# A change to a kernel

A Trainium2 kernel in raw Bass. Each change is traced through the code before it is run; then its result is given, and at the end why.

## The inputs

From the reference program:

~~~python
D_MODEL = 1024
BATCH = 1
SEQ = 256
DEPTH = 1
DEC_BATCH = 8
DEC_SEQ = 8
PAST_LEN = 2048
PAGE_SIZE = 128
D_CONF = D_MODEL
CONF_KERNEL = 31
D_SSM = D_MODEL
SSM_HEAD_DIM = 64
SSM_HEADS = D_SSM // SSM_HEAD_DIM
SSM_GROUPS = 2
SSM_HPG = SSM_HEADS // SSM_GROUPS
SSM_STATE = 128
SSM_CONV = 4
SSD_CHUNK = 128
XBC_DIM = D_SSM + 2 * SSM_GROUPS * SSM_STATE
D_MIX = D_CONF + D_SSM
IN_COLS = 2 * D_CONF + D_SSM + XBC_DIM + SSM_HEADS
MOE_GROUPS = 4
EXPERTS_PER_GROUP = 8
N_EXPERTS = MOE_GROUPS * EXPERTS_PER_GROUP
TOP_K_INNER = 2
D_EXPERT = D_MODEL // 2
EPS = 1e-6
kernel_name = 'hymba_conformer_ssd_hmoe_step'
~~~

The reference program's inputs, by name, type and shape:

~~~text
x_prompt: float32 [1, 256, 1024]
x_sample: float32 [8, 8, 1024]
state_conf_conv: float32 [1, 8, 30, 1024]
state_ssm_conv: float32 [1, 8, 3, 1536]
state_ssm: float32 [1, 8, 16, 64, 128]
ln_mix: float32 [1, 1024]
w_in: float32 [1, 1024, 4624]
conf_dw_w: float32 [1, 31, 1024]
conf_dw_b: float32 [1, 1024]
conf_ln_g: float32 [1, 1024]
conf_ln_b: float32 [1, 1024]
ssm_conv_w: float32 [1, 4, 1536]
ssm_conv_b: float32 [1, 1536]
ssm_dt_bias: float32 [1, 16]
ssm_a_log: float32 [1, 16]
ssm_d: float32 [1, 16]
ssm_norm_g: float32 [1, 1024]
w_out: float32 [1, 2048, 1024]
ln_ffn: float32 [1, 1024]
router_group_w: float32 [1, 1024, 4]
router_group_b: float32 [1, 4]
router_expert_w: float32 [1, 4, 1024, 8]
router_expert_b: float32 [1, 4, 8]
expert_w_gate: float32 [1, 32, 1024, 512]
expert_w_up: float32 [1, 32, 1024, 512]
expert_w_down: float32 [1, 32, 512, 1024]
ln_final: float32 [1024]
~~~

## The kernel

This version passes the check below. Parts that the changes do not touch are left out, as marked.

~~~python
from contextlib import ExitStack
import concourse.bass as bass
from concourse import mybir
ALU = mybir.AluOpType
ACT = mybir.ActivationFunctionType
AX = mybir.AxisListType
F32 = mybir.dt.float32
I32 = mybir.dt.int32
P = 128
D = 1024
KD = D // P
TP = 256
NB, TB = 8, 8
TS = NB * TB
T = TP + TS
TILES = [(0, 128), (128, 128), (256, 64)]
NC = D // P
KW = 31
HIST = KW - 1
SW = 4
SH = SW - 1
H, HD, NS, G = 16, 64, 128, 2
XBC = D + 2 * G * NS
XC_N = XBC // P
C_UA, C_UB, C_Z, C_X, C_DT = 0, D, 2 * D, 3 * D, 3 * D + XBC
SEQ_W = HIST + TB
U_W = HIST + TP + NB * SEQ_W
XSEQ_W = SH + TB
X_W = SH + TP + NB * XSEQ_W
# ... lines 30 to 32 left out
CAP = 64
# ... lines 34 to 42 left out
    for i in range(NE // 2):
        units += [(m, 2 * i + j) for j in range(2) for m in range(2)]
        if i:
            units += [(2, 2 * i - 2), (2, 2 * i - 1)]
    return units + [(2, NE - 2), (2, NE - 1)]
# ... lines 48 to 53 stand in the diff
        own = range(4 * half, 4 * half + 4)
        jobs += [(("in", "b", c), "act") for c in own]
        if half == 0:
            jobs += [(("par",), "act"), (("spar",), "act")]
            jobs += [(("cst", h, q), "act") for h in range(2) for q in range(2)]
        jobs += [(("in", "a", c), "act") for c in own]
    jobs += [(("in", "dt", 0), "act")]
    for c in range(XC_N):
        jobs += [(("in", "x", c), "act")]
        if c == 0:
            jobs += [(("dtT",), "act")]
        if c == 1:
            jobs += [(("ut", q), "act") for q in range(2)] + [(("us", q), "act") for q in range(2)]
    def z(c):
        return [(("in", "z", c), "act")]
    def scan_a(r):
        own = [(("xT", r, q), "dve") for q in range(2)] + [(("bc", r), "dve"), (("ac", r), "act")]
        return own + [(("seg", r, q), "act") for q in range(4)]
# ... lines 72 to 86 stand in the diff
        jobs += [(("sts", c, q), "dve") for q in range(2)]
    jobs += [((name,), "act") for name in ("rms4", "rms14", "rms", "rms1")]
    for c in range(2, NC):
        jobs += [(("sts", c, q), "dve") for q in range(2)]
    jobs += [(("out", 0, q), "dve") for q in range(2)] + [(("out", 1, 0), "dve")]
    jobs += [(("h2", 0, q), "dve") for q in range(2)] + [(("out", 1, 1), "dve")]
    jobs += [(("h2", 1, q), "dve") for q in range(2)] + [(("outs",), "dve")]
    jobs += [(("lg",), "dve")] + [(("h2", 2, q), "dve") for q in range(2)]
    jobs += [(("lg2",), "dve"), (("rank",), "dve"), (("first",), "dve"), (("slots",), "dve")]
    return jobs
JOBS = bank_jobs()
J = {name: n for n, (name, _) in enumerate(JOBS)}
# ... lines 99 to 112 stand in the diff
            b = k
        if name in own:
            k = own[name]
        else:
            b = (b + 1) % (6 if n < N_CONV else 8)
            while held.get(b, 0) > n:
# ... lines 119 to 121 left out
        prev.append(last.get(k))
# ... lines 123 to 125 left out
def moe_jobs():
    tokens = lambda i: [("tokens", (i, h), "xgt", 2 * i + h + 1) for h in range(2)]
    down = lambda i: [("down", 2 * i + j, "yo", 2 * i + j + 1) for j in range(2)]
    jobs = tokens(0)
    for i in range(NE // 2):
        jobs += [("gate", 2 * i + j, "hid", 2 * i + j + 1) for j in range(2)]
        jobs += tokens(i + 1) if i + 1 < NE // 2 else []
        jobs += down(i - 1) if i else []
        jobs += [("hidden", i, "hidt", i + 1)]
    return jobs + down(NE // 2 - 1)
MOE_JOBS = moe_jobs()
M = {(kind, at): n for n, (kind, at, _, _) in enumerate(MOE_JOBS)}
RANK = {}
for _who in ("act", "dve"):
    for _i, _n in enumerate([n for n, (_, who) in enumerate(JOBS) if who == _who]):
        RANK[_n] = _i
def build(nc, A, O):
    hn_dram = nc.dram_tensor("hn_scratch", (T, D), F32).ap()
    with ExitStack() as ctx:
# ... lines 145 to 147 left out
        def S(name):
            if name not in sems:
                sems[name] = ctx.enter_context(nc.semaphore("s_" + name))
            return sems[name]
        bank = [ctx.enter_context(nc.psum_tensor(f"bank{i}", [P, 512], F32)) for i in range(8)]
# ... lines 153 to 156 left out
        ra = sb("region_a", [P, NC * U_W + KD * T])
# ... lines 158 to 160 left out
        vv, yt = (vy[:, NC * T * i:NC * T * i + NC * T].rearrange("p (c t) -> p c t", c=NC) for i in range(2))
# ... lines 162 to 165 left out
        ident = sb("ident", [P, P])
        masks = sb("masks", [P, 5 * P])
        tri, later, before, ones = (masks[:, P * i:P * i + P] for i in range(4))
        trib, laterb = (masks[:, 4 * P + TS * i:4 * P + TS * i + TS] for i in range(2))
        bmask = sb("bmask", [P, NB])
        bmask4 = sb("bmask4", [P, NB // 2])
        par = sb("par", [P, NC, N_PAR])
        spar = sb("spar", [P, XC_N, SW + 1])
# ... lines 174 to 178 left out
        ssq = sb("ssq", [P, 8])
# ... lines 180 to 185 left out
        u = ra[:, 0:NC * U_W].rearrange("p (c t) -> p c t", c=NC)
        u_seq = u[:, :, HIST + TP:].rearrange("p c (b w) -> p c b w", b=NB)
        ht = ra[:, NC * U_W:].rearrange("p (k t) -> p k t", k=KD)
        xb = rb[:, :].rearrange("p (c t) -> p c t", c=XC_N)
        xb_seq = xb[:, :, SH + TP:].rearrange("p c (b w) -> p c b w", b=NB)
        pst, sst, sstate = yf[0:N_PAR, 0:D], zf[0:SW + 1, 0:XBC], vf[0:NB * SH, 0:XBC]
# ... lines 192 to 194 left out
        usc = vv[:, :, TP:T]
        tmp = xtf[:, 0:XC_N * TS]
        xs_rows = xtf[0:TS, 768:768 + XBC]
        wdt = xtf[:, 2304:2304 + KD * H].rearrange("p (k h) -> p k h", k=KD)
        ut_rows, us_rows = xcf[0:HIST, 0:D], xcf[0:TS, D:2 * D]
        xtail_rows = yf[0:SH, 0:XBC]
        dtr = yf[0:H, 1600:1600 + T + TS]
# ... lines 202 to 204 left out
        bt = [xtf[:, 2816:3072], rb[:, 3072:3328]]
        bt2 = rb[:, 3584:3712]
        cbm2 = rb[:, 3712:3776]
        cbm = [xs[:, 4 * r:4 * r + 4, :].rearrange("p c t -> p (c t)").rearrange("p (g i) -> p g i", g=G)
               for r in range(2)]
# ... lines 210 to 216 stand in the diff
        xw2 = xtf[:, 2304:2816]
        cm = ring[:, 4, 2 * D:2 * D + G * 576].rearrange("p (g x) -> p g x", g=G)
        eb = ring[:, 0, 0:D].rearrange("p (c i) -> p c i", c=NC)
        hp = ring[:, 0, D:2 * D].rearrange("p (c n) -> p c n", c=NC)
        hpt = ring[:, 0, 2 * D:3 * D].rearrange("p (c n) -> p c n", c=NC)
        xcs = ring[:, 0, 3 * D + T:3 * D + T + 5 * P]
        lnr = ring[:, 0, 3 * D:3 * D + T]
        dtk2, dta2, eat, dte2 = (dt2[:, i, :] for i in range(4))
# ... lines 225 to 231 stand in the diff
        hn = vy[:, 0:3 * D].rearrange("p (r d) -> p r d", r=3)
        xgt = zf[:, 0:D].rearrange("p (k s) -> p k s", k=KD)
        xgt_more = zf[:, 0:512].rearrange("p (k s) -> p k s", k=KD)
        hidt = xcx[:, 4096:4608].rearrange("p (k s) -> p k s", k=4)
        hidt_more = xcx[:, 4096:4352].rearrange("p (k s) -> p k s", k=4)
        own_half = [slice(CAP * b, CAP * b + CAP) for b in range(2)]
        sil = [ra[own_half[b], UNIT:UNIT + 512] for b in range(2)]
        hid = [ra[own_half[b], UNIT + 512:UNIT + 1024] for b in range(2)]
        yo = zf[:, D:2 * D]
# ... lines 241 to 243 left out
        gfin, gfin_few = ra[:, 0:D], ra[:, D:D + 512]
# ... lines 245 to 247 left out
        def moe(n):
            at[0] += n
            assert at[0] <= NC * U_W + KD * T
            return ra[:, at[0] - n:at[0]]
        r3 = lambda t: t.rearrange("p (r n) -> p r n", r=3)
        lg = r3(moe(3 * 36))
# ... lines 254 to 292 left out
        def bc(ap, shape):
            return ap.to_broadcast(shape)
# ... lines 295 to 298 left out
        def wait_apart(eng, sem, value):
            eng.wait_ge(S("ident"), 1)
            eng.wait_ge(sem, value)
        filled = S("filled")
        free = {"act": S("act_read"), "dve": S("dve_read")}
        def take(pe, *name):
            n = J[name]
            if PREV[n] is not None:
                pe.wait_ge(free[JOBS[PREV[n]][1]], RANK[PREV[n]] + 1)
            return bank[BANK[n]]
        def got(eng, *name):
            eng.wait_ge(filled, J[name] + 1)
            return bank[BANK[J[name]]]
# ... lines 312 to 314 left out
        def after_read(eng, *name):
            eng.wait_ge(*read_of(name))
# ... lines 317 to 341 left out
        def _(sp_):
# ... lines 343 to 353 left out
            def slot_free(n):
                if n >= R:
                    old = UNITS[n - R]
                    if old == "o3":
                        sp_.wait_ge(filled, J[("outs",)] + 1)
                    elif old[0] == "o":
                        sp_.wait_ge(S("wo_used"), int(old[1]) + 1)
                    else:
                        sp_.wait_ge(filled, J[last[old]] + 1)
            def load_unit(n):
# ... lines 364 to 366 left out
                else:
                    c0 = col[kind] + 512 * i
# ... lines 369 to 388 left out
            def load_states(half):
                slot_free(N_MIX + half)
                for c in range(4 * half, 4 * half + 4):
                    sp_.dma_start(h0[c], pair(A["state_ssm"], c)).then_inc(S(f"h0_in{half}"), 16)
            load_states(0)
            sp_.wait_ge(filled, J[("seg", 1, 3)] + 1)
# ... lines 395 to 399 left out
            sp_.wait_ge(filled, J[("yos",)] + 1)
            load_unit(n_o0 + 1)
            sp_.wait_ge(S("v_norm"), 1)
# ... lines 403 to 413 left out
            sp_.wait_ge(filled, J[("sts", NC - 1, 1)] + 1)
# ... lines 415 to 422 left out
            sp_.wait_ge(filled, J[("lg2",)] + 1)
# ... lines 424 to 467 left out
            sp_.dma_start(few[:, 0:512], y_few[0:TS, :]).then_inc(S("y_out"), 16)
# ... lines 469 to 471 left out
        def _(pool):
            own = [0]
            def link(ins):
                own[0] += 1
                ins.then_inc(S("pool_own"), 1)
                pool.wait_ge(S("pool_own"), own[0])
            pool.memset(rst[:, :], 1.0)
            link(pool.memset(ssq[:, :], 0.0))
            pool.memset(ssq[:, 7:8], EPS).then_inc(S("eps"), 1)
# ... lines 481 to 488 left out
            sel(ident[:, :], [[-1, P]], ALU.not_equal, 1.0, 0, 1).then_inc(S("ident"), 1)
# ... lines 490 to 514 left out
            def tap(k):
# ... lines 516 to 522 left out
                pool.wait_ge(filled, J[("us", 1)] + 1)
# ... lines 524 to 535 left out
            pool.wait_ge(filled, J[("in", "x", 3)] + 1)
            link(pool.memset(cm, 0.0))
            pool.wait_ge(S("dta"), 1)
            pool.tensor_tensor(smask2, bc(laterb[:, :].unsqueeze(1), [P, H // G, TS]),
                               bc(dta2.unsqueeze(2), [P, H // G, TS]), ALU.mult).then_inc(S("smask2"), 1)
            pool.wait_ge(filled, J[("in", "x", 7)] + 1)
            for r in range(2):
                pool.tensor_tensor(smask[r], bc(later[:, :].unsqueeze(1), [P, H, P]),
                                   bc(dta[:, r, :].unsqueeze(2), [P, H, P]), ALU.mult).then_inc(S("smask"), 1)
            after_read(pool, "in", "x", XC_N - 1)
            pool.tensor_copy(xb_seq[:, :, :, SH:], xs[:, :, :].rearrange("p c (b t) -> p c b t", b=NB))                .then_inc(S("xs_moved"), 1)
# ... lines 547 to 560 left out
            for r in range(2):
                pool.wait_ge(S("dte"), r + 1)
                after_read(pool, "xT", r, 1)
                pool.tensor_tensor(xw[r].rearrange("p (h c) -> p h c", h=H),
                                   xdt[r].rearrange("p (h c) -> p h c", h=H),
                                   bc(dte[:, r, :].unsqueeze(2), [P, H, HD]), ALU.mult).then_inc(S("xw"), 1)
                if r == 0:
                    pool.wait_ge(S("xact_s"), 1)
                    diag = cm.rearrange("p g (b w) -> p g b w", w=TB * NB + TB)[:, :, :, 0:TB]
                    pool.tensor_copy(diag, xc[:, NC + G:NC + 2 * G, TP:T].rearrange("p g (b t) -> p g b t", b=NB))\
                        .then_inc(S("cm"), 1)
# ... lines 572 to 591 left out
            pool.wait_ge(filled, J[("outs",)] + 1)
# ... lines 593 to 625 left out
        def _(pe):
            pe.wait_ge(S("ident"), 1)
# ... lines 628 to 644 left out
            def parameters_T():
# ... lines 646 to 656 left out
                for h in range(2):
                    for q in range(2):
                        pt = take(pe, "cst", h, q)
                        for c in range(4):
                            cc = 4 * q + c
                            ins = pe.transpose(pt[:, 120 * c:120 * c + 120], cstate[h][:, P * cc:P * cc + P],
                                               ident[0:120, 0:120])
                        ins.then_inc(filled, 1)
            for half in range(2):
                for c in range(4 * half, 4 * half + 4):
                    project(("in", "b", c), f"ub{half}", c % 4)
                if half == 0:
                    parameters_T()
                for c in range(4 * half, 4 * half + 4):
                    project(("in", "a", c), f"ua{half}", c % 4)
            pe.wait_ge(S("wdt_in"), 16)
            project(("in", "dt", 0), None, 0)
            for c in range(XC_N):
                project(("in", "x", c), f"x{c // 4}", c % 4)
                if c == 0:
                    after_read(pe, "in", "dt", 0)
                    pt = take(pe, "dtT")
                    for r in range(2):
                        pe.transpose(pt[:, H * r:H * r + H], dtr[:, P * r:P * r + P], ident[0:H, 0:H])
                    ins = pe.transpose(pt[:, 2 * H:3 * H], dtr[:, TP:TP + P], ident[0:H, 0:H])
                    ins.then_inc(filled, 1)
                if c == 1:
                    pe.wait_ge(S("glu"), NC)
                    for q in range(2):
                        pt = take(pe, "ut", q)
                        for k in range(4):
                            ins = pe.transpose(pt[0:HIST, P * k:P * k + P], u[:, 4 * q + k, TP:TP + HIST],
                                               ident[:, :])
                        ins.then_inc(filled, 1)
                    for q in range(2):
                        pt = take(pe, "us", q)
                        for k in range(4):
                            ins = pe.transpose(pt[0:TS, P * k:P * k + P], usc[:, 4 * q + k, :], ident[:, :])
                        ins.then_inc(filled, 1)
            def chunk_sums(name, chunks):
                pt = take(pe, name)
                for i, chunk in enumerate(chunks):
                    j = 32 * (i % 4)
                    ins = pe.matmul(pt[j:j + 32, 0:T], ones[:, 0:32], chunk, start=i < 4, stop=i >= len(chunks) - 4)
                ins.then_inc(filled, 1)
            def total(name, quarters):
                after_read(pe, name + "4")
                pe.matmul(take(pe, name)[:, 0:T], ones[:, :], quarters, start=True, stop=True).then_inc(filled, 1)
            def z_tile(c):
                project(("in", "z", c), f"z{c // 4}", c % 4)
# ... lines 707 to 716 stand in the diff
                for g in range(G):
                    ins = pe.matmul(pt[:, 256 + P * g:256 + P * g + P], xc[:, NC + g, tt], xc[:, NC + G + g, tt],
                                    start=True, stop=True)
                ins.then_inc(filled, 1)
                pe.wait_ge(S("dta"), 1)
                pt = take(pe, "ac", r)
                pe.matmul(pt[:, 0:H], later[:, :], dta[:, r, :], start=True, stop=True).then_inc(filled, 1)
                pe.wait_ge(S("smask"), r + 1)
                for q in range(4):
                    pt = take(pe, "seg", r, q)
                    for k in range(4):
                        ins = pe.matmul(pt[:, P * k:P * k + P], smask[r][:, 4 * q + k, :], tri[:, :],
                                        start=True, stop=True)
                    ins.then_inc(filled, 1)
            def scan_b(r):
                pe.wait_ge(S("mdone"), r + 1)
                for q in range(2):
                    pt = take(pe, "yd", r, q)
# ... lines 735 to 742 left out
                for q in range(2):
                    pt = take(pe, "st", r, q)
# ... lines 745 to 749 left out
            half = lambda g: slice(TS * g, TS * g + TS)
            tt2 = slice(TP, T)
            def scan_sample():
                pe.wait_ge(S("xact_s"), 1)
                pt = take(pe, "xT2")
                for k in range(4):
                    ins = pe.transpose(pt[:, P * k:P * k + P], xcs[:, P * k:P * k + P], ident[:, :])
                ins.then_inc(filled, 1)
                pt = take(pe, "bc2")
                pe.transpose(pt[:, 0:P], xcs[:, 4 * P:5 * P], ident[:, :])
                for g in range(G):
                    ins = pe.matmul(pt[half(g), P:P + TS], xc[:, NC + g, tt2], xc[:, NC + G + g, tt2],
                                    start=True, stop=True)
                ins.then_inc(filled, 1)
                pt = take(pe, "ac2")
                for g in range(G):
                    pe.matmul(pt[half(g), 0:8], trib[half(g), :], dta2[half(g), :], start=True, stop=True)
                    ins = pe.matmul(pt[half(g), 8:16], laterb[half(g), :], dta2[half(g), :], start=True, stop=True)
                ins.then_inc(filled, 1)
                pe.wait_ge(S("smask2"), 1)
                pt = take(pe, "seg2")
                for k in range(8):
                    for g in range(G):
                        ins = pe.matmul(pt[half(g), TS * k:TS * k + TS], smask2[half(g), k, :], trib[half(g), :],
                                        start=True, stop=True)
                ins.then_inc(filled, 1)
                for g in range(G):
                    pt = take(pe, "eb2", g)
                    for k in range(8):
                        ins = pe.matmul(pt[64 * (k % 2):64 * (k % 2) + 64, NB * (k // 2):NB * (k // 2) + NB],
                                        bc(dta2[half(g), k:k + 1], [TS, HD]), bmask[half(g), :],
                                        start=True, stop=True)
                    ins.then_inc(filled, 1)
            z_tile(0)
            z_tile(1)
            after_read(pe, "in", "x", XC_N - 1)
            for q in range(3):
                pt = take(pe, "xtail", q)
                for k in range(4):
                    ins = pe.transpose(pt[0:SH, P * k:P * k + P], xb[:, 4 * q + k, TP:TP + SH], ident[:, :])
                ins.then_inc(filled, 1)
            for q in range(3):
                pt = take(pe, "xs", q)
                for k in range(4):
                    ins = pe.transpose(pt[0:TS, P * k:P * k + P], xs[:, 4 * q + k, :], ident[:, :])
                ins.then_inc(filled, 1)
            z_tile(2)
            pe.wait_ge(S("conv"), NC)
            pe.wait_ge(S("conv_s"), 1)
            chunk_sums("mean4", [vv[:, c, :] for c in range(NC)])
            z_tile(3)
# ... lines 801 to 809 stand in the diff
                for k in range(4):
                    for hh in range(2):
                        hd = 2 * (4 * q + k) + hh
# ... lines 813 to 818 stand in the diff
            after_read(pe, "st", 0, 1)
            for q in range(2):
                pt = take(pe, "hpT", q)
# ... lines 822 to 829 stand in the diff
                for k in range(4):
# ... lines 831 to 837 stand in the diff
                pt = take(pe, "yds", g)
                for k in range(8):
                    ins = pe.matmul(pt[64 * (k % 2):64 * (k % 2) + 64, TS * (k // 2):TS * (k // 2) + TS],
                                    xdt2[half(g), HD * k:HD * k + HD], seg2[half(g), k, :], start=True, stop=True)
# ... lines 842 to 844 left out
            pe.wait_ge(S("cm"), 1)
            yos = take(pe, "yos")
            def states_T(b):
                for q in range(2):
                    pt = take(pe, "h0T", b, q)
# ... lines 850 to 869 stand in the diff
                pe.wait_ge(S("bm"), 1)
                for q in range(2):
                    rows = slice(TS * g + 32 * q, TS * g + 32 * q + 32)
                    pt = take(pe, "sts", c, q)
                    pe.matmul(pt[:, :].rearrange("p (b n) -> p b n", b=4), xw2[rows, P * (c % 4):P * (c % 4) + P],
                              bm[rows, :, :], start=True, stop=True).then_inc(filled, 1)
            ob = [take(pe, "out", r, q) for r in range(2) for q in range(2)] + [take(pe, "outs")]
            def out_rows(c, r, q):
                w = landed(pe, f"o{c // 4}").rearrange("p (c n) -> p c n", c=4)[:, c % 4, 512 * q:512 * q + 512]
                mix = vv[:, c, toks(r)] if c < NC else yt[:, c - NC, toks(r)]
# ... lines 880 to 887 stand in the diff
                    for q in range(2):
# ... lines 889 to 894 stand in the diff
                    pe.wait_ge(S("ysq"), 1)
                    chunk_sums("rms4", [sq[:, k, :] for k in range(4)])
                    chunk_sums("rms14", [sq[:, 4 + k, :] for k in range(4)])
                if c == 3:
                    total("rms", rs[:, 0, :])
                    total("rms1", rs[:, 1, :])
# ... lines 901 to 907 left out
            def h2_T(r):
                n = TILES[r][1]
                pe.wait_ge(S("x2"), r + 1)
                for q in range(2):
                    pt = take(pe, "h2", r, q)
                    for k in range(4):
                        ins = pe.transpose(pt[:, P * k:P * k + n], xt[0:n, r, 4 * q + k:D:KD], ident[0:n, 0:n])
                    ins.then_inc(filled, 1)
            def logits(pt, r):
                t0, n = TILES[r]
                after_read(pe, "h2", r, 1)
# ... lines 919 to 928 left out
            pt = take(pe, "lg")
# ... lines 930 to 934 left out
            logits(take(pe, "lg2"), 2).then_inc(filled, 1)
# ... lines 936 to 973 left out
            slot_values(take(pe, "slots")).then_inc(filled, 1)
# ... lines 975 to 1013 left out
            def down_half(to, x, wd, q):
                for k in range(4):
                    for h in range(2):
                        c0 = D * k + 512 * q + 256 * h
# ... lines 1018 to 1034 left out
            def combine_most(i):
                pe.wait_ge(S("places"), i + 1)
                pe.wait_ge(S("yo"), 2 * i + 2)
# ... lines 1038 to 1070 left out
            with pe.If(over > CAP):
                pe.wait_ge(S("yo"), NE)
# ... lines 1073 to 1091 left out
            pe.wait_ge(S("yo"), NE - 1)
# ... lines 1093 to 1095 left out
            pe.wait_ge(S("yo"), NE)
# ... lines 1097 to 1101 left out
        def _(act):
# ... lines 1103 to 1108 left out
            act.activation(rst[:, 0:3], ssq[:, 0:3], ACT.Sqrt, scale=1.0 / D, bias=ssq[:, 7:8]).then_inc(S("rt"), 1)
# ... lines 1110 to 1139 left out
            for half in range(2):
# ... lines 1141 to 1145 left out
                for c in range(4 * half, 4 * half + 4):
# ... lines 1147 to 1149 left out
                    act.activation(uac[c % 2], pt[:, 0:T], ACT.Copy).then_inc(free["act"], 1)
# ... lines 1151 to 1153 left out
            act.activation(dtr[:, T:T + TS], pt[0:H, TP:T], ACT.Copy).then_inc(free["act"], 1)
# ... lines 1155 to 1157 left out
            for c in range(XC_N):
                pt = got(act, "in", "x", c)
                act.activation(xb[:, c, SH:SH + TP], pt[:, 0:TP], ACT.Copy)
                act.activation(xs[:, c, :], pt[:, TP:T], ACT.Copy).then_inc(free["act"], 1)
# ... lines 1162 to 1166 left out
                if c == 3:
# ... lines 1168 to 1170 left out
                    act.activation(sp[:, 1, :], sp[:, 0, :], ACT.Exp, scale=-1.0).then_inc(S("dt_exp"), 1)
                if c == 1:
# ... lines 1173 to 1176 left out
                    after_read(act, "us", 1)
# ... lines 1178 to 1181 left out
            def z_tile(c, func):
                act.activation(zz[:, c, :], got(act, "in", "z", c)[:, 0:T], func).then_inc(free["act"], 1)
            c4 = lambda t: t[:, :].rearrange("p (c i) -> p c i", c=4)
            def scan_a(r):
                act.activation(dte[:, r, :], got(act, "ac", r)[:, 0:H], ACT.Exp).then_inc(free["act"], 1)
                after_read(act, "ac", r)
                act.sem_inc(S("dte"), 1)
                for q in range(4):
                    act.activation(seg[r][:, 4 * q:4 * q + 4, :], c4(got(act, "seg", r, q)), ACT.Exp)\
                        .then_inc(free["act"], 1)
            def quarters(name, dst):
                act.activation(dst, got(act, name)[:, 0:T], ACT.Copy, scale=1.0 / 32).then_inc(free["act"], 1)
            z_tile(0, ACT.Silu)
            z_tile(1, ACT.Silu)
# ... lines 1196 to 1200 left out
            after_read(act, "xs", 2)
            act.dma_start(O["new_ssm_conv_prompt"][0, 0], xtail_rows).then_inc(S("x_out"), 16)
            for t in range(SH):
                act.dma_start(O["new_ssm_conv_sample"][0, :, t, :], xs_rows[TB - SH + t:TS:TB, :])\
                    .then_inc(S("x_out"), 16)
            z_tile(2, ACT.Silu)
            quarters("mean4", lnr)
            act.wait_ge(S("xconv_s"), 1)
            act.activation(xcs[:, 0:4 * P].rearrange("p (k g t) -> p k g t", k=4, g=G),
                           xc[:, 0:NC, TP:T].rearrange("p (g k) t -> p k g t", g=G), ACT.Silu)
            act.activation(xcs[:, 4 * P:5 * P].rearrange("p (g t) -> p g t", g=G), xc[:, NC:NC + G, TP:T], ACT.Silu)\
# ... lines 1212 to 1231 stand in the diff
            for q in range(2):
                act.activation(hp[:, 4 * q:4 * q + 4, :], c4(got(act, "st", 0, q)), ACT.Copy).then_inc(free["act"], 1)
            pt = got(act, "ac2")
            act.activation(eat, pt[:, 0:8], ACT.Exp)
            act.activation(dte2, pt[:, 8:16], ACT.Exp).then_inc(free["act"], 1)
            act.activation(seg2, got(act, "seg2")[:, :].rearrange("p (h i) -> p h i", h=8), ACT.Exp)\
                .then_inc(free["act"], 1)
            for g in range(G):
# ... lines 1240 to 1264 stand in the diff
            quarters("rms14", rs[:, 1, :])
            for g, name in enumerate(("rms", "rms1")):
                pt = got(act, name)
                act.activation(rs[:, g, :], pt[:, 0:T], ACT.Sqrt, scale=1.0 / (D // G), bias=ssq[:, 7:8])\
                    .then_inc(free["act"], 1)
            def square2(r):
                n = TILES[r][1]
                act.wait_ge(S("x2"), r + 1)
                act.activation(zf[0:n, 0:D], xt[0:n, r, :], ACT.Square, accum_out=ssq[0:n, r:r + 1])\
                    .then_inc(S("sq2"), 1)
                act.wait_ge(S("sq2"), r + 1)
                act.activation(rst[:, r:r + 1], ssq[:, r:r + 1], ACT.Sqrt, scale=1.0 / D, bias=ssq[:, 7:8])\
                    .then_inc(S("rt2"), 1)
            def normed(r):
                n = TILES[r][1]
                act.wait_ge(S("rinv"), r + 1)
                act.activation(hn[0:n, r, :], xt[0:n, r, :], ACT.Copy, scale=rst[0:n, 3 + r:4 + r])\
                    .then_inc(S("hn"), 1)
            for r, (t0, n) in enumerate(TILES):
# ... lines 1284 to 1291 left out
            def silu(e):
# ... lines 1293 to 1295 left out
                act.activation(sil[b], job_bank("gate", e)[0:CAP, :], ACT.Silu).then_inc(S("sil"), 1)
            def rows_back(e):
                act.wait_ge(S("dn_done"), e + 1)
                pt = job_bank("down", e)
                for q in range(2):
                    ins = act.activation(yo[own_half[e % 2], 512 * q:512 * q + 512],
                                         pt[CAP * q:CAP * q + CAP, :], ACT.Copy)
                ins.then_inc(S("yo"), 1)
# ... lines 1304 to 1314 left out
            with act.If(over > CAP):
                with act.Fori(0, MAXPASS - 1) as q:
                    with act.Fori(0, NE) as e:
                        n = q * NE + e
                        act.wait_ge(S("sl_gu"), n + 1)
                        act.activation(sil[0], b_gu[0:CAP, :], ACT.Silu).then_inc(S("sl_sil"), 1)
# ... lines 1321 to 1324 left out
            def square3(m, i, to):
                act.wait_ge(S("summed"), i + 1)
                act.activation(junk, acc[m][:, :], ACT.Square, accum_out=to).then_inc(S("sq3"), 1)
                act.wait_ge(S("sq3"), i + 1)
            def part(to, of, rows):
                act.activation(to, of, ACT.Identity, scale=1.0 / D, bias=ssq[rows, 7:8]).then_inc(S("part3"), 1)
            def root(to, of, rest, n):
                act.wait_ge(S("part3"), n)
                act.activation(to, of, ACT.Sqrt, scale=1.0 / D, bias=rest).then_inc(S("rt3"), 1)
# ... lines 1334 to 1351 left out
        def _(dve):
            own = [0]
            def link(ins):
                own[0] += 1
                ins.then_inc(S("dve_own"), 1)
                dve.wait_ge(S("dve_own"), own[0])
# ... lines 1358 to 1366 left out
            for r, (t0, n) in enumerate(TILES):
                for q in range(2):
                    pt = got(dve, "xt", r, q)
                    v = pt[:, :].rearrange("p (k t) -> p k t", k=4)[:, :, 0:n]
                    tt_(ht[:, 4 * q:4 * q + 4, toks(r)], v,
                        bc(lnmix[:, 4 * q:4 * q + 4].unsqueeze(2), [P, 4, n]), ALU.mult).then_inc(free["dve"], 1)
            def conv(src, dst, w, bias_row, taps, chunks, ready, sem, step, between=None):
                n = 0
                for c0 in range(0, chunks, 2):
# ... lines 1376 to 1378 left out
                    for k in range(taps):
                        for c in (c0, c0 + 1):
# ... lines 1381 to 1386 left out
                            else:
                                dve.wait_ge(step, n if k == taps - 1 and c > c0 else n - 1)
# ... lines 1389 to 1395 left out
            def softplus(c0):
# ... lines 1397 to 1416 left out
                link(stt(dta[:, :, :], dtk[:, :, :], -1.0, bc(alog[:, :].unsqueeze(1), [P, 3, H]),
                         ALU.mult, ALU.mult))
                for dst, src in ((dtk2, dtk), (dta2, dta)):
                    for g in range(G):
                        rows = slice(TS * g, TS * g + TS)
                        ins = dve.tensor_copy(dst[rows, :], src[rows, 2, 8 * g:8 * g + 8])
                ins.then_inc(S("dta"), 1)
            after_read(dve, "par")
            conv(u, vv, par, R_DWB, KW, NC, lambda c: dve.wait_ge(S("glu"), c + 1), S("conv"), S("tap"), softplus)
            dve.wait_ge(S("u_out"), 16 * (1 + NB))
            dve.wait_ge(S("conv"), NC)
            conv(xb, xc, spar, SW, SW, XC_N, lambda c: after_read(dve, "in", "x", c), S("xconv"), S("xtap"))
            pt = got(dve, "mean")
            stt(vv[:, :, :], bc(pt[:, 0:T].unsqueeze(1), [P, NC, T]), -1.0 / D, vv[:, :, :], ALU.mult, ALU.add)\
                .then_inc(free["dve"], 1)
            after_read(dve, "mean")
            dve.sem_inc(S("v_mean"), 1)
            c4 = lambda t: t[:, :].rearrange("p (c i) -> p c i", c=4)
            def scan_in(r):
                for q in range(2):
                    pt = got(dve, "xT", r, q)
                    tt_(xdt[r][:, 512 * q:512 * q + 512].rearrange("p (h c) -> p h c", h=8),
                        pt[:, :].rearrange("p (h c) -> p h c", h=8),
                        bc(dtk[:, r, 8 * q:8 * q + 8].unsqueeze(2), [P, 8, HD]), ALU.mult).then_inc(free["dve"], 1)
                pt = got(dve, "bc", r)
                dve.tensor_copy(bt[r], pt[:, 0:G * NS])
                tt_(cbm[r], pt[:, 256:512].rearrange("p (g i) -> p g i", g=G),
                    bc(tri[:, :].unsqueeze(1), [P, G, P]), ALU.mult).then_inc(free["dve"], 1)
            def scan_mul(r):
                after_read(dve, "bc", r)
                for q in range(4):
                    after_read(dve, "seg", r, q)
                    v = seg[r][:, 4 * q:4 * q + 4, :]
                    ins = tt_(v, v, bc(cbm[r][:, q // 2:q // 2 + 1, :], [P, 4, P]), ALU.mult)
                ins.then_inc(S("mdone"), 1)
            dve.wait_ge(S("xs_moved"), 1)
            scan_in(0)
            scan_mul(0)
# ... lines 1455 to 1460 stand in the diff
            pt = got(dve, "bc2")
            dve.tensor_copy(bt2, pt[:, 0:P])
            tt_(cbm2, pt[:, P:P + TS], trib[:, :], ALU.mult).then_inc(free["dve"], 1)
            after_read(dve, "bc2")
            after_read(dve, "seg2")
            tt_(seg2, seg2, bc(cbm2.unsqueeze(1), [P, 8, TS]), ALU.mult).then_inc(S("mdone"), 1)
            after_read(dve, "ac2")
# ... lines 1468 to 1476 stand in the diff
                    .then_inc(free["dve"], 1)
            after_read(dve, "yo", 1)
            for q in range(2):
                v = yt[:, 4 * q:4 * q + 4, toks(1)]
                tt_(v, v, c4(got(dve, "yd", 1, q)), ALU.add).then_inc(free["dve"], 1)
            for q in range(2):
                pt = got(dve, "st", 1, q)
                for k in range(4):
                    c = 4 * q + k
                    ins = stt(hp[:, c, :], hp[:, c, :], eb[:, c, P - 1:P], pt[:, P * k:P * k + P], ALU.mult, ALU.add)
                ins.then_inc(free["dve"], 1)
            after_read(dve, "st", 1, 1)
            dve.sem_inc(S("hp_done"), 1)
            for g in range(G):
# ... lines 1491 to 1501 stand in the diff
            pt = got(dve, "yoT")
            v = yt[:, :, TP:T].rearrange("p (g k) t -> p g k t", g=G)
            tt_(v, v, pt[:, :].rearrange("p (k g t) -> p g k t", k=4, g=G), ALU.add).then_inc(free["dve"], 1)
            after_read(dve, "yoT")
            def state_update(c):
                for q in range(2):
                    pt = got(dve, "sts", c, q)
# ... lines 1509 to 1513 left out
                after_read(dve, "sts", c, 1)
                dve.sem_inc(S("h0_new"), 1)
            for c in range(NC):
                ins = stt(yt[:, c, :], xc[:, c, :], dsk[:, c:c + 1], yt[:, c, :], ALU.mult, ALU.add)
            link(ins)
            dve.wait_ge(S("z_done"), 1)
            tt_(yt[:, :, :], yt[:, :, :], zz[:, :, :], ALU.mult).then_inc(S("gated"), 1)
            after_read(dve, "eb2", 1)
            for c in range(2):
                state_update(c)
            for g, name in enumerate(("rms", "rms1")):
                after_read(dve, name)
                link(dve.reciprocal(rs[:, g, :], rs[:, g, :]))
                for k in range(4):
                    c = 4 * g + k
                    ins = stt(yt[:, c, :], yt[:, c, :], par[:, c, R_NG:R_NG + 1], rs[:, g, :], ALU.mult, ALU.mult)
# ... lines 1530 to 1533 left out
            def out_add(r, halves):
# ... lines 1535 to 1538 left out
                if q == 1:
                    after_read(dve, "out", r, 1)
# ... lines 1541 to 1549 left out
            def h2_gain(r):
                n = TILES[r][1]
                for q in range(2):
                    pt = got(dve, "h2", r, q)
                    v = pt[:, :].rearrange("p (k t) -> p k t", k=4)[:, :, 0:n]
                    tt_(h2t[:, 4 * q:4 * q + 4, toks(r)], v,
                        bc(lnffn[:, 4 * q:4 * q + 4].unsqueeze(2), [P, 4, n]), ALU.mult).then_inc(free["dve"], 1)
            def inverse(r):
                dve.wait_ge(S("rt2"), r + 1)
                dve.reciprocal(rst[:, 3 + r:4 + r], rst[:, r:r + 1]).then_inc(S("rinv"), 1)
# ... lines 1560 to 1584 left out
            def wide(n, w):
# ... lines 1586 to 1594 left out
            tt_(sg4, groups, wide(M_SSUM, NG), ALU.subtract).then_inc(S("g_in"), 1)
# ... lines 1596 to 1624 left out
            tt_(first.rearrange("p u (j s) -> p u j s", j=2), bc(slotno.unsqueeze(1).unsqueeze(1), [P, 3, 2, CAP]),
                bc(first_at.unsqueeze(3), [P, 3, 2, CAP]), ALU.is_equal).then_inc(S("first"), 1)
            dve.tensor_copy(cnt, pt[:, 3 * NE:4 * NE])
            tt_(tee, ee, bc(r3(pt[:, 0:3 * NE]).unsqueeze(1), [P, 2, 3, NE]), ALU.mult).then_inc(free["dve"], 1)
# ... lines 1629 to 1645 left out
            def pair_values(pt):
                for j in range(2):
                    rows = slice(CAP * j, CAP * j + CAP)
# ... lines 1649 to 1651 left out
            def pair_indices(pt):
                for j in range(2):
                    rows = slice(CAP * j, CAP * j + CAP)
# ... lines 1655 to 1659 left out
            def tokens(i, h):
                dve.wait_ge(S("xg_T"), 2 * i + h + 1)
                src = job_bank("tokens", (i, h))
                tt_(xgt[:, 4 * h:4 * h + 4, :], src[:, :].rearrange("p (k s) -> p k s", k=4),
                    bc(lnffn[:, 4 * h:4 * h + 4].unsqueeze(2), [P, 4, P]), ALU.mult).then_inc(S("xgt"), 1)
# ... lines 1665 to 1692 left out
            ins.then_inc(S("yo"), 1)
# ... lines 1694 to 1696 left out
            half_back(job_bank("hidden", NE // 2 - 1), 1).then_inc(S("yo"), 1)
# ... lines 1698 to 1745 left out
    arrays, ins, outs = {}, {}, {}
# ... lines 1747 to 1749 left out
        ins[name] = nc.dram_tensor(f"in_{name}", a.shape, mybir.dt.from_np(a.dtype), kind="ExternalInput").ap()
# ... lines 1751 to 1755 left out
~~~

## The check

Each version is built for the chip and then run in the instruction-level simulator with its race detector on. The run must end, and the outputs must be finite and agree with the reference within bounds. A version can fail by a data race, a semaphore race, a deadlock, NaN or inf, wrong values, a read of memory that it has not written, or a refusal by the build. The simulator fills memory that was never written with NaN and refuses most reads of bytes that still belong to an earlier tile.

## Change 1, to the kernel above

~~~diff
--- before.py
+++ after.py
@@ -48,6 +48,7 @@
 EXPERT = expert_units()
 E_AT = {unit: j for j, unit in enumerate(EXPERT)}
 R_DWB, R_LNG, R_LNB, R_NG, N_PAR = KW, KW + 1, KW + 2, KW + 3, KW + 4
+STATE_ORDER = [b + NB // 2 * j for b in range(NB // 2) for j in range(2)]
 def bank_jobs():
     jobs = [(("xt", r, q), "dve") for r in range(3) for q in range(2)]
     for half in range(2):
@@ -72,15 +73,15 @@
     jobs += z(0) + z(1)
     jobs += [(("xtail", q), "act") for q in range(3)] + [(("xs", q), "act") for q in range(3)]
     jobs += z(2) + [(("mean4",), "act")] + z(3) + [(("mean",), "dve")] + z(4) + z(5)
-    jobs += scan_a(0) + z(6) + scan_a(1) + [(("eb", q), "act") for q in range(2)] + z(7)
+    jobs += scan_a(0) + z(6) + [(("var4",), "act")] + scan_a(1) + [(("eb", q), "act") for q in range(2)]
+    jobs += [(("var",), "act")] + z(7)
     jobs += [((kind, 0, q), "act") for kind in ("yd", "st") for q in range(2)]
     jobs += [(("xT2",), "dve"), (("bc2",), "dve"), (("ac2",), "act"), (("seg2",), "act")]
     jobs += [(("eb2", g), "act") for g in range(G)]
-    jobs += [(("hpT", q), "act") for q in range(2)] + [(("var4",), "act")] + [(("yo", q), "dve") for q in range(2)]
-    jobs += [(("var",), "act")]
+    jobs += [(("hpT", q), "act") for q in range(2)] + [(("yo", q), "dve") for q in range(2)]
     jobs += [((kind, 1, q), "dve") for kind in ("yd", "st") for q in range(2)]
     jobs += [(("yds", g), "dve") for g in range(G)]
-    for b in range(NB):
+    for b in STATE_ORDER:
         jobs += [(("h0T", b, 0), "act"), (("h0T", b, 1), "dve")]
     jobs += [(("yos",), "dve"), (("yoT",), "dve")]
     for c in range(2):
@@ -99,14 +100,15 @@
 N_CONV = J[("xT", 0, 0)]
 OUT_JOBS = [("out", r, q) for r in range(2) for q in range(2)] + [("outs",)]
 def bank_table():
-    aside = {J[("h0T", 0, 0)]: [("yos",)], J[("sts", 0, 0)]: OUT_JOBS, J[("h2", 0, 0)]: [("lg",)]}
+    fixed = {("yos",): 2}
+    aside = {J[("h0T", 0, 0)]: [("yos",)], J[("yoT",)]: OUT_JOBS, J[("h2", 0, 0)]: [("lg",)]}
     until = {name: J[name] + 1 for name in (("yos",), ("lg",))}
     until.update({name: len(JOBS) for name in OUT_JOBS})
     banks, prev, last, held, own = [], [], {}, {}, {}
     b = -1
     for n, (name, _) in enumerate(JOBS):
         for wide in aside.get(n, []):
-            k = 3 + OUT_JOBS.index(wide) if wide in OUT_JOBS else (b + 1) % 8
+            k = 3 + OUT_JOBS.index(wide) if wide in OUT_JOBS else fixed.get(wide, (b + 1) % 8)
             while held.get(k, 0) > n:
                 k = (k + 1) % 8
             own[wide], held[k] = k, until[wide]
@@ -210,7 +212,7 @@
         seg = [ra[:, H * P * r:H * P * r + H * P].rearrange("p (h i) -> p h i", h=H) for r in range(2)]
         seg2 = ra[:, 4096:4608].rearrange("p (h i) -> p h i", h=H // G)
         yob = ra[:, 4096:4608]
-        h0t = [ra[:, D * i:D * i + D] for i in range(2)]
+        h0t = [ra[:, D * i:D * i + D] for i in range(4)]
         smask = [ring[:, 5, H * P * r:H * P * r + H * P].rearrange("p (h i) -> p h i", h=H) for r in range(2)]
         smask2 = xtf[:, 2304:2816].rearrange("p (h i) -> p h i", h=H // G)
         xw = [ring[:, 4, D * r:D * r + D] for r in range(2)]
@@ -225,7 +227,7 @@
         ebd = sp[:, 0:2, :].rearrange("p a b -> p (a b)")[:, 0:TS].rearrange("p (c b) -> p c b", c=NC)
         h0 = [ring[:, (N_MIX + c // 4) % R, D * (c % 4):D * (c % 4) + D].rearrange("p (b n) -> p b n", b=NB)
               for c in range(NC)]
-        vsq = ht
+        vsq = yt
         rs = ra[:, 0:2 * T].rearrange("p (g t) -> p g t", g=G)
         sq = rb[:, 0:NC * T].rearrange("p (c t) -> p c t", c=NC)
         h2t = ra[:, 0:KD * T].rearrange("p (k t) -> p k t", k=KD)
@@ -707,10 +709,12 @@
             def scan_a(r):
                 tt = toks(r)
                 for q in range(2):
+                    pe.wait_ge(S("xact"), q + 1)
                     pt = take(pe, "xT", r, q)
                     for k in range(4):
                         ins = pe.transpose(pt[:, P * k:P * k + P], xc[:, 4 * q + k, tt], ident[:, :])
                     ins.then_inc(filled, 1)
+                pe.wait_ge(S("xact"), 3)
                 pt = take(pe, "bc", r)
                 for g in range(G):
                     pe.transpose(pt[:, P * g:P * g + P], xc[:, NC + g, tt], ident[:, :])
@@ -801,9 +805,10 @@
             total("mean", lnr)
             z_tile(4)
             z_tile(5)
-            pe.wait_ge(S("xact"), 1)
             scan_a(0)
             z_tile(6)
+            pe.wait_ge(S("vsq"), 1)
+            chunk_sums("var4", [vsq[:, c, :] for c in range(NC)])
             scan_a(1)
             for q in range(2):
                 pt = take(pe, "eb", q)
@@ -813,6 +818,7 @@
                         ins = pe.matmul(pt[64 * hh:64 * hh + 64, P * k:P * k + P],
                                         bc(dta[:, 1, hd:hd + 1], [P, HD]), tri[:, :], start=True, stop=True)
                 ins.then_inc(filled, 1)
+            total("var", lnr)
             z_tile(7)
             scan_b(0)
             scan_sample()
@@ -822,8 +828,6 @@
                 for k in range(4):
                     ins = pe.transpose(pt[:, P * k:P * k + P], hp[:, 4 * q + k, :], ident[:, :])
                 ins.then_inc(filled, 1)
-            pe.wait_ge(S("vsq"), 1)
-            chunk_sums("var4", [vsq[:, c, :] for c in range(NC)])
             after_read(pe, "hpT", 1)
             for q in range(2):
                 pt = take(pe, "yo", q)
@@ -831,7 +835,6 @@
                     ins = pe.matmul(pt[:, P * k:P * k + P], hpt[:, 4 * q + k, :], xc[:, NC + G + q, toks(1)],
                                     start=True, stop=True)
                 ins.then_inc(filled, 1)
-            total("var", lnr)
             scan_b(1)
             pe.wait_ge(S("mdone"), 3)
             for g in range(G):
@@ -850,20 +853,26 @@
                     for k in range(4):
                         ins = pe.transpose(pt[:, P * k:P * k + P], h0[4 * q + k][:, b, :], ident[:, :])
                     ins.then_inc(filled, 1)
-            states_T(0)
-            for b in range(NB):
-                if b + 1 < NB:
-                    states_T(b + 1)
+            for b in STATE_ORDER[0:2]:
+                states_T(b)
+            for i in range(NB // 2):
+                for b in STATE_ORDER[2 * i + 2:2 * i + 4]:
+                    states_T(b)
                 for g in range(G):
-                    after_read(pe, "h0T", b, g)
-                    ins = pe.matmul(yos[half(g), :], cm[:, g, TS * b:TS * b + TS], h0t[b % 2][:, 512 * g:512 * g + 512],
-                                    start=b == 0, stop=b == NB - 1)
-                ins.then_inc(S("yos_b") if b < NB - 1 else filled, 1)
-            after_read(pe, "yos")
-            pt = take(pe, "yoT")
-            for k in range(4):
-                ins = pe.transpose(pt[:, P * k:P * k + P], yob[:, P * k:P * k + P], ident[:, :])
-            ins.then_inc(filled, 1)
+                    for j in range(2):
+                        b = STATE_ORDER[2 * i + j]
+                        after_read(pe, "h0T", b, g)
+                        rows, c0 = TS * g + 32 * j, TS * b + 32 * j
+                        ins = pe.matmul(yos[rows:rows + 32, :], cm[:, g, c0:c0 + 32],
+                                        h0t[(2 * i + j) % 4][:, 512 * g:512 * g + 512],
+                                        start=i == 0, stop=i == NB // 2 - 1)
+                ins.then_inc(S("yos_b") if i < NB // 2 - 1 else filled, 1)
+            def sample_rows_T():
+                after_read(pe, "yos")
+                pt = take(pe, "yoT")
+                for k in range(4):
+                    ins = pe.transpose(pt[:, P * k:P * k + P], yob[:, P * k:P * k + P], ident[:, :])
+                ins.then_inc(filled, 1)
             def state_update(c):
                 g = c // 4
                 pe.wait_ge(S("xw2"), 1)
@@ -880,8 +889,8 @@
                 dst = ob[2 * r + q][:, :] if r < 2 else ob[4][64 * q:64 * q + 64, :]
                 return pe.matmul(dst, mix, w, start=c == 0, stop=c == 2 * NC - 1)
             for c in range(2 * NC - 4):
-                if c == 0:
-                    pe.wait_ge(S("v_done"), 1)
+                if c < NC:
+                    pe.wait_ge(S("v_done"), c + 1)
                 if c == NC:
                     pe.wait_ge(S("y_done"), 1)
                 for r in range(3):
@@ -889,6 +898,8 @@
                         ins = out_rows(c, r, q)
                 if c % 4 == 3:
                     ins.then_inc(S("wo_used"), 1)
+                if c == 0:
+                    sample_rows_T()
                 if c < 2:
                     state_update(c)
                 if c == 2:
@@ -1212,20 +1223,23 @@
                 .then_inc(S("xcs"), 1)
             act.wait_ge(S("xcs"), 1)
             act.activation(xc[:, :, TP:T], xc[:, :, TP:T], ACT.Silu).then_inc(S("xact_s"), 1)
-            for c in range(3, 6):
-                z_tile(c, ACT.Silu)
-            act.wait_ge(S("xconv"), XC_N)
             for q in range(3):
+                z_tile(3 + q, ACT.Silu)
+                act.wait_ge(S("xconv"), 4 * q + 4)
                 v = xc[:, 4 * q:4 * q + 4, 0:TP]
-                ins = act.activation(v, v, ACT.Silu)
-            ins.then_inc(S("xact"), 1)
+                act.activation(v, v, ACT.Silu).then_inc(S("xact"), 1)
             scan_a(0)
+            act.wait_ge(S("x_out"), 16 * (1 + SH))
+            act.wait_ge(S("v_mean"), 1)
+            act.activation(vsq, vv[:, :, :], ACT.Square).then_inc(S("vsq"), 1)
             z_tile(6, ACT.Copy)
+            quarters("var4", lnr)
             scan_a(1)
             for q in range(2):
                 act.activation(eb[:, 4 * q:4 * q + 4, :], c4(got(act, "eb", q)), ACT.Exp).then_inc(free["act"], 1)
+            act.activation(lnr, got(act, "var")[:, 0:T], ACT.Sqrt, scale=1.0 / D, bias=ssq[:, 7:8])\
+                .then_inc(free["act"], 1)
             z_tile(7, ACT.Copy)
-            act.wait_ge(S("x_out"), 16 * (1 + SH))
             for q in range(2):
                 act.activation(yt[:, 4 * q:4 * q + 4, toks(0)], c4(got(act, "yd", 0, q)), ACT.Copy)\
                     .then_inc(free["act"], 1)
@@ -1240,25 +1254,23 @@
                 act.activation(ebd[:, 4 * g:4 * g + 4, :],
                                got(act, "eb2", g)[:, 0:32].rearrange("p (c b) -> p c b", c=4), ACT.Exp)\
                     .then_inc(free["act"], 1)
-            act.wait_ge(S("v_mean"), 1)
-            act.activation(vsq, vv[:, :, :], ACT.Square).then_inc(S("vsq"), 1)
             for q in range(2):
                 act.activation(hpt[:, 4 * q:4 * q + 4, :], c4(got(act, "hpT", q)), ACT.Copy).then_inc(free["act"], 1)
-            quarters("var4", lnr)
-            act.activation(lnr, got(act, "var")[:, 0:T], ACT.Sqrt, scale=1.0 / D, bias=ssq[:, 7:8])\
-                .then_inc(free["act"], 1)
             after_read(act, "in", "z", 7)
             act.activation(zz[:, 6:8, :], zz[:, 6:8, :], ACT.Silu).then_inc(S("z_done"), 1)
             act.wait_ge(S("v_norm"), 1)
-            for b in range(NB):
+            def v_silu(c):
+                act.activation(vv[:, c, :], vv[:, c, :], ACT.Silu, scale=par[:, c, R_LNG:R_LNG + 1],
+                               bias=par[:, c, R_LNB:R_LNB + 1]).then_inc(S("v_done"), 1)
+            for c in range(4):
+                v_silu(c)
+            for c, b in enumerate(STATE_ORDER):
                 pt = got(act, "h0T", b, 0)
-                if b >= 2:
-                    act.wait_ge(S("yos_b"), b - 1)
-                act.activation(h0t[b % 2][:, 0:512], pt[:, :], ACT.Copy).then_inc(free["act"], 1)
-                c = b
-                ins = act.activation(vv[:, c, :], vv[:, c, :], ACT.Silu, scale=par[:, c, R_LNG:R_LNG + 1],
-                                     bias=par[:, c, R_LNB:R_LNB + 1])
-            ins.then_inc(S("v_done"), 1)
+                if c >= 4:
+                    act.wait_ge(S("yos_b"), c // 2 - 1)
+                act.activation(h0t[c % 4][:, 0:512], pt[:, :], ACT.Copy).then_inc(free["act"], 1)
+                if c < 4:
+                    v_silu(4 + c)
             act.wait_ge(S("gated"), 1)
             act.activation(sq, yt[:, :, :], ACT.Square).then_inc(S("ysq"), 1)
             quarters("rms4", rs[:, 0, :])
@@ -1455,6 +1467,9 @@
             dve.wait_ge(S("xconv_s"), 1)
             scan_in(1)
             scan_mul(1)
+            after_read(dve, "var")
+            link(dve.reciprocal(lnr, lnr))
+            tt_(vv[:, :, :], vv[:, :, :], bc(lnr.unsqueeze(1), [P, NC, T]), ALU.mult).then_inc(S("v_norm"), 1)
             h8 = lambda t: t.rearrange("p (h c) -> p h c", h=8)
             pt = got(dve, "xT2")
             tt_(h8(xdt2), h8(pt[:, :]), bc(dtk2.unsqueeze(2), [P, 8, HD]), ALU.mult).then_inc(free["dve"], 1)
@@ -1468,9 +1483,6 @@
             tt_(h8(xw2), h8(xdt2), bc(dte2.unsqueeze(2), [P, 8, HD]), ALU.mult).then_inc(S("xw2"), 1)
             tt_(bm, bc(bt2.unsqueeze(1), [P, NB // 2, NS]), bc(bmask4[:, :].unsqueeze(2), [P, NB // 2, NS]), ALU.mult)\
                 .then_inc(S("bm"), 1)
-            after_read(dve, "var")
-            link(dve.reciprocal(lnr, lnr))
-            tt_(vv[:, :, :], vv[:, :, :], bc(lnr.unsqueeze(1), [P, NC, T]), ALU.mult).then_inc(S("v_norm"), 1)
             after_read(dve, "eb", 1)
             for q in range(2):
                 tt_(yt[:, 4 * q:4 * q + 4, toks(1)], c4(got(dve, "yo", q)), eb[:, 4 * q:4 * q + 4, :], ALU.mult)\
@@ -1491,11 +1503,11 @@
                 dve.tensor_copy(yt[:, 4 * g:4 * g + 4, TP:T],
                                 got(dve, "yds", g)[:, 0:256].rearrange("p (c i) -> p c i", c=4))\
                     .then_inc(free["dve"], 1)
-            for b in range(NB):
+            for c, b in enumerate(STATE_ORDER):
                 pt = got(dve, "h0T", b, 1)
-                if b >= 2:
-                    dve.wait_ge(S("yos_b"), b - 1)
-                dve.tensor_copy(h0t[b % 2][:, 512:1024], pt[:, :]).then_inc(free["dve"], 1)
+                if c >= 4:
+                    dve.wait_ge(S("yos_b"), c // 2 - 1)
+                dve.tensor_copy(h0t[c % 4][:, 512:1024], pt[:, :]).then_inc(free["dve"], 1)
             pt = got(dve, "yos")
             tt_(h8(yob), h8(pt[:, :]), bc(eat.unsqueeze(2), [P, 8, HD]), ALU.mult).then_inc(free["dve"], 1)
             after_read(dve, "yds", 1)
~~~

### Trace

1. Hunks in order.
   - `STATE_ORDER` = [0,4,1,5,2,6,3,7].
   - `bank_jobs`: `var4` moves after z6, `var` after `eb`; `h0T` follows `STATE_ORDER`.
   - `bank_table`: `yos` fixed at bank 2; `OUT_JOBS` banks 3..7 reserved from `yoT` on.
   - `h0t`: four slots, `ra` columns 0..4095.
   - `vsq` moves from `ht` to `yt`.
   - PE `scan_a`: `xact` waits 1, 2, 3; PE `var4`/`var` moved.
   - PE state loop: quadrant matmuls into `yos`; `yos_b` counts pairs.
   - PE `yoT` moves after the first `out_rows`; `v_done` counts chunks.
   - ACT: silu of `xc` in thirds; `vsq`, `var4`, `var` earlier; `v_silu` split.
   - DVE: `v_norm` earlier; `h0T` copies use four slots.

2. Job order against PE order. Jobs: scan_a(0), z6, var4, scan_a(1), eb 0/1, var, z7, yd0, st0. PE: `scan_a(0)`, `z_tile(6)`, `chunk_sums("var4"...)`, `scan_a(1)`, eb, `total("var", lnr)`, `z_tile(7)`, `scan_b(0)`. These agree, so `filled` values name the right jobs. ACT reads ac0, seg0, z6, var4, ac1, seg1, eb, var, z7, yd0, so `RANK` agrees. DVE reads no moved job. For the tail, jobs are yos, yoT, sts 0, sts 1, rms4. PE issues yos, then within c=0 `sample_rows_T()` and `state_update(0)`, then c=1. The out matmuls at c=0 add nothing to `filled`. Orders agree.

3. Banks. At n=J[h0T 0 0], `yos` takes 2, held until J[yos]+1; nothing else is shown held there. With `b = k`, the first h0T goes to 3, and sixteen h0T jobs rotate over the seven banks other than 2. Does a bank wait close a cycle? Entries 4 and 5 are h0T jobs 8..11, whose predecessors are 1..4, entries 0..2, read with no `yos_b` wait. Entries 6 and 7 are jobs 12..15, predecessors 5..8; job 8 (entry 4) waits `yos_b` 1, which PE raised at i=0, before issuing job 12. No cycle. At J[yoT], 2 is not held past n, OUT takes 3..7, and yoT goes to a bank among 0..2. `take` for each OUT bank waits for its last h0T reader, whose last `yos_b` need is 2, already raised. The DVE read of `yos` in bank 2 does not meet the first out matmuls in 3..7. The remaining lines of the table (119 to 121, 123 to 125) are left out.

4. Four open groups in `yos`. `rows = TS*g + 32*j` gives 0, 32, 64, 96, each 32 rows, with `start=i == 0`. Would one start clear another group's bits? The Trainium skill's PSUM page makes the zero region a bank times the written quadrants, and each group owns one quadrant. All bits of a quadrant are cleared by its own first matmul, and i=1..3 accumulate. These are column tiles with the full 128-row contraction, and the start partitions match legal tile positions.

5. Are the half-width columns enough? The diagonal of `cm` sits at 72*b..72*b+7, so in the 64-wide window of b it occupies columns 8b..8b+7. For j=0, b=i: 0, 8, 16, 24 lie in 0..31. For j=1, b=i+4: 32, 40, 48, 56 lie in 32..63, where `c0 = TS*b + 32*j` begins. For b=7, c0=480 and end 512 is under 576. The omitted products were with zeros. Values hold.

6. Slots of `h0t`. Entries 0,1 use slots 0,1 and are read at i=0; 2,3 use slots 2,3 at i=1. Writers of entries 4,5 wait `yos_b` 1; entries 6,7 wait 2 (`c // 2 - 1`). PE raises 1, 2, 3 for i=0..2, and `filled` at i=3. The increment rides on the g=1, j=1 matmul; PE matmuls complete in program order, so it covers all four. PE issues entries 2,3 before matmul 0, and `STATE_ORDER[8:10]` is empty at i=3. `after_read` per g covers the ACT half and the DVE half.

7. Slots 2,3 now cover `seg[1]` (2048..4095). Does a copy overwrite it while it is read? The copy follows `filled` of an h0T job, later in PE order than the `scan_b(1)` yd jobs that read it. DVE's own multiply precedes `mdone` 2, on which that PE work waited. `yob` starts at 4096, beyond the last slot. Closed.

8. `vsq` in `yt`. This memory also held `xtail_rows` and `dtr`. ACT first waits `x_out` for 16*(1+SH), all four transfers, and has seen seg 0 3 filled, which follows the PE transposes of `dtr`. `v_mean` orders the read of `vv`. PE waits `vsq`. The next writers of `yt` are ACT at yd0 and DVE at yo and yds, all behind `filled` values later than var4. Another live alias of `yt` could only stand in omitted definitions. One suspicion is `xdt`, but ACT already wrote `yt` tokens 0..127 in every chunk upon yd 0 while `xdt[1]` was live, so a full-row operand there is excluded; this does not prove every column range.

9. `lnr`. PE's mean matmul reads it before var4 fills; `quarters("var4", lnr)` comes after that fill. `total` waits `after_read` var4. ACT's Sqrt overwrites `lnr` only after var is filled. DVE's `after_read(dve, "var")` precedes the linked reciprocal. The `vv` multiply follows ACT's square through PE. ACT waits `v_norm` before any `v_silu`. Does DVE waiting here stall PE? PE up to var needs no DVE read later than those of xT1 and bc1, made in `scan_in(1)` before this wait. `mdone` 2 is already signalled. No cycle.

10. `xact`. ACT silus chunks 0..3, 4..7, 8..11 after `xconv` 4, 8, 12. PE transposes of group q wait q+1, and `bc` waits 3. Conv works pairs in ascending order, but its increment lines are left out; the old count XC_N over twelve chunks indicates one each. The in-place silu touches columns 0..255 of finished chunks, disjoint from conv outputs still in progress. z4 and z5 now read between silus, while DVE's conv waits only on `xb` evacuations already issued by ACT, and PE reaches z5 without `xact`. Mean's job is filled before z4. No cycle.

11. `v_done`. Increments come 0..7 in chunk order; PE waits c+1 for c<8. ACT's 4..7 interleave with entries 0..3, needing no out matmul. Does an unseen waiter still use value 1 as "all done"? None is printed; later writes over `vv` (`hn`) follow `x2`, after the out sums. SP's weight o0 precedes `load_unit(n_o0 + 1)`, whose wait is yos, so out c=0 ahead of yoT adds no wait on SP for yoT.

12. `yoT`: `after_read(pe, "yos")` covers `yob`, which DVE wrote with the same instruction. DVE adds it to `yt` before `gated`, and `y_done` gates c>=8, so late yoT is safe for the output sums. ACT's `sq` waits `gated`; `rs` at `ra` 0 is written after `rms4` fills, beyond the yos reads.

13. Weighing: no printed line gives a fault. The riskiest new access is `vsq` over `yt`, closed by the `x_out` wait before it and the `filled` waits of later writers. Residual risk lies in omitted aliases and waiters. The forecast is that the check passes.

Verdict before the run: it passes the check (chance of passing: 84 in 100).

### Result

The version failed with a data race.

~~~text
PsumBankConflict: PSUM bank conflict (core 0): PE WRITE(bank6) and the earlier DVE READ(bank6) both use PSUM bank 6, partitions 0-31, and nothing orders them: the earlier instruction is DVE instruction #327 and engine PE is only synchronized with DVE instructions through #296.
Prior Instruction I-4857 : DVE TensorScalarPtr wait:S[s_xtap]>=35 out=[dt.float32@xcx_set+3200:[[4608, 128], [1, 256]]] in=[dt.float32@region_b_set+3473:[[4164, 128], [1, 256]], dt.float32@spar_set+53:[[60, 128], [1, 1]], dt.float32@bank6_set:[[512, 128], [1, 256]]] op0=AluOpType.mult reverse0=False op1=AluOpType.add reverse1=False apply_transpose=False is_tensor_scalar_addr=False is_scalar_tensor_tensor=True is_tensor_tensor_scan=False negate_second_output=False  update:S[s_xconv]++1
Current Instruction I-1273 :  PE Matmult wait:S[s_xact]>=1 out=[dt.float32@bank6_set:[[512, 128], [1, 128]]] in=[dt.float32@ident_set:[[128, 128], [1, 128]], dt.float32@xcx_set:[[4608, 128], [1, 128]]] start_tensor_calc=True stop_tensor_calc=True is_transpose=True tile_size=(128, 128) tile_position=(0, 0) 
~~~

## Trying a fix

PE's write is the first transpose of `("xT", 0, 0)` into bank 6, behind `xact` 1. The earlier DVE instruction #327 reads bank 6 and writes `xc` at 3200 = 10·T: the last tap of chunk 10. `xact` 1 now stands for `xconv` 4, chunk 3's last tap, 31 instructions earlier at four taps per chunk in pairs: #296. `N_CONV = J[("xT", 0, 0)]` ends the six-bank rotation there, so the conv's private banks enter at that job. The old first wait covered all XC_N chunks; the new `pe.wait_ge(S("xact"), q + 1)` does not. `("xT", 0, 1)` follows into bank 7, likely the odd chunks' accumulator. A repair that retains the early transposes and the conv's banks must keep both jobs out of banks 6 and 7 until `bc`, which waits for `xact` 3. Moving `N_CONV` retains the early transposes; a full wait would undo them.

~~~diff
--- before.py
+++ after.py
@@ -98,5 +98,5 @@
 JOBS = bank_jobs()
 J = {name: n for n, (name, _) in enumerate(JOBS)}
-N_CONV = J[("xT", 0, 0)]
+N_CONV = J[("bc", 0)]
 OUT_JOBS = [("out", r, q) for r in range(2) for q in range(2)] + [("outs",)]
 def bank_table():
~~~

Both xT jobs of chunk 0 now take banks 0 and 1, whose earlier jobs `z` 2 and `mean4` ACT reads without needing PE's scan. Bank 6 next serves `("seg", 0, 2)`, after `xact` 3 and thus all twelve chunks. Forty-two jobs from bank 0 end at bank 1, so the fixed `yos` bank 2 is the next in turn. The shifted predecessors form no visible cycle. Hidden uses of `N_CONV` and another alias fault remain the risk. Chance of passing: 82 in 100.

The patched version passed the check.

The run confirms that opening banks 6 and 7 at `("bc", 0)` removes the conflict; the patched version was not run on a chip. It cures the fault and keeps the whole change and its early `xact` waits. The two xT jobs now reuse banks 0 and 1, so they wait for ACT's reads of `z` 2 and `mean4`. Reading #296 as chunk 3's last tap assumes one instruction per tap in left-out lines of `conv`. Its use of bank 7 is inferred as well, since the message shows bank 6 alone.

## Why change 1 failed

The Trainium skill's PSUM page gives the rule: accesses of two engines to one bank and quadrant need ordering. Before the change, one `xact` rise after `act.wait_ge(S("xconv"), XC_N)` supplied it. A chip could be harmed too (not run): accesses that overlap in time raise `PSUM_COLLISION` and can return wrong reads, and even without such overlap the transpose can overwrite a partial sum before it is used.

The trace in hindsight. Step 10 went wrong. It closed the early `xact` waits because the silu columns are "disjoint from conv outputs still in progress". It compared SBUF columns only and assumed that `conv` owned nothing else that PE could touch. Step 3 checked the bank table for `yos`, h0T, yoT and OUT, and never asked what the weaker wait did to xT.

The printed `b = (b + 1) % (6 if n < N_CONV else 8)` shows two banks withheld until exactly the job whose full conv wait the diff removes. That points to the reservation before any run.

Step 2 also says "DVE reads no moved job". DVE reads every `("h0T", b, 1)`, and those are reordered; the orders still agree because the job list, PE and DVE all follow `STATE_ORDER`. Step 13's forecast that the check passes falls with step 10.

To carry over. When a wait for a whole phase is split into partial waits, check every resource the old wait released, including PSUM banks reserved by a job-index limit such as `N_CONV`. A bank may pass to another engine only behind a wait that covers its last use; here, moving the limit to the first job behind the final partial wait does that.
